# A change to a kernel

A Trainium2 kernel in raw Bass. Each change is traced through the code before it is run; then its result is given, and at the end why.

## The inputs

From the reference program:

~~~python
D_MODEL = 1024
BATCH = 1
SEQ = 256
DEPTH = 1
D_MIX = 512
N_BRANCH = 3
GLA_HEADS = 4
GLA_DK = 64
GLA_DV = 128
GLA_RANK = 16
GLA_TAU = 16.0
GLA_CHUNK = 64
POOL_WINDOWS = (2, 4, 8, 16)
POOL_GROUPS = 4
POOL_GC = D_MIX // POOL_GROUPS
MOBA_HEADS = 8
MOBA_DH = D_MIX // MOBA_HEADS
MOBA_BLOCK = 256
MOBA_TOPK = 3
MOBA_QBLOCK = 128
D_FF = -(-8 * D_MODEL // (3 * 256)) * 256
EPS = 1e-6
NEG = -1e30
IN_SIZES = (GLA_HEADS * GLA_DK, GLA_HEADS * GLA_DK, GLA_HEADS * GLA_DV, GLA_RANK,
            GLA_HEADS * GLA_DV, D_MIX, D_MIX, D_MIX, D_MIX, N_BRANCH * D_MODEL)
D_IN = sum(IN_SIZES)
CHUNK = 64
NEG_BIG = -1e30
HG_HEADS = 8
HG_DK = 128
HG_DV = 128
HG_QK = HG_HEADS * HG_DK
HG_W = HG_HEADS * HG_DV
ML_HEADS = 4
ML_DQK = 128
ML_DV = 256
ML_CONV = 4
ML_QK = ML_HEADS * ML_DQK
ML_W = ML_HEADS * ML_DV
MB_HEADS = 16
MB_P = 64
MB_GROUPS = 4
MB_N = 128
MB_CONV = 4
MB_W = MB_HEADS * MB_P
MB_CONV_DIM = MB_W + 2 * MB_GROUPS * MB_N
D_FF_2 = 2816
FFN_CONV = 3
def setup_inputs(seed=0):
    out = dict(first_inputs(seed))
    for name, value in second_inputs(seed + 1).items():
        if name != "x":
            out[name + "_2"] = value
    return out
def setup_inputs(seed=0):
    import zlib
    import numpy as np
    out = dict(_drawn_inputs(seed))
    spreads = {}
    factors = {'hg_norm_g_2': 7.161,
     'ml_conv_b_2': 8.0,
     'ml_norm_g_2': 7.109,
     'mb_conv_b_2': 6.664,
     'mb_d_2': 4.949,
     'mb_norm_g_2': 3.735,
     'ffn_conv_b_2': 6.475,
     'norm2_g_2': 5.228}
    for name, (base, spread) in spreads.items():
        noise = np.random.default_rng([zlib.crc32(name.encode()), seed]).standard_normal(out[name].shape)
        drawn = base * np.exp(spread * noise) if base else spread * noise
        out[name] = jnp.asarray(drawn.astype(out[name].dtype))
    for name, factor in factors.items():
        out[name] = (out[name] * factor).astype(out[name].dtype)
    return out
~~~

## The kernel

This version passes the check below. Parts that the changes do not touch are left out, as marked.

~~~python
import concourse.bass as bass
from concourse import mybir
from contextlib import ExitStack
import numpy as np
F32 = mybir.dt.float32
F32R = mybir.dt.float32r
I32 = mybir.dt.int32
ACT = mybir.ActivationFunctionType
ALU = mybir.AluOpType
AX = mybir.AxisListType
T = 256
D = 1024
KT = D // 128
FF = 2816
FT = FF // 128
# ... lines 16 to 18 left out
RING = 3
# ... lines 20 to 24 left out
LQ, LK, LV, LO = 32, 36, 40, 24
# ... lines 26 to 33 left out
PAIRS1 = (
    [("B", "copy", GQ, 0.125)] + [("B", "copy", GK, 1.0)]
    + [("B", "copy", GR + 2 * j, 1.0) for j in range(2)]
    + [("A", "copyA", GV + j, 2) for j in range(2)]
    + [("B", "copy", MQ + 2 * j, 0.125) for j in range(2)]
    + [("B", "copy", MK + 2 * j, 1.0) for j in range(2)]
    + [("A", "copyA", MV + j, 2) for j in range(2)]
    + [("B", "copy", PU + 2 * j, 1.0) for j in range(2)]
    + [("B", "tanh", GATE1 + 2 * j, 0.5) for j in range(12)]
    + [("BR1", "mix1", j, 0) for j in range(6)]
    + [("T", "none", j, 0) for j in range(4)]
)
_order = "ooxxoxxoxxxx"
SSD_ORDER = [(what, _order[:n].count(what)) for n, what in enumerate(_order)]
LAST_O = _order.rindex("o")
PAIRS2 = (
    [("B", "copy", at + 2 * j, 1.0) for half in ((0, 1), (2, 3)) for at in (HFG, HQ) for j in half]
# ... lines 51 to 57 stand in the diff
    + [("Y0", "mix2", j, 0) for j in range(4)]
    + [("B", "tanh", GATE2[1] + 2 * j, 0.5) for j in range(4)]
    + [("Y1", "mix2", j, 1) for j in range(4)]
    + [("B", "tanh", GATE2[2] + 2 * j, 0.5) for j in range(4)]
    + [("Y0", "mix2", j, 2) for j in range(4)]
    + [("T", "none", j, 0) for j in range(4)]
)
N1, N2, NF = len(PAIRS1), len(PAIRS2), FT + FT // 2
FFN1 = N1
BLK2 = N1 + NF
FFN2 = BLK2 + N2
NPAIRS = FFN2 + NF
PAIR = dict(enumerate(PAIRS1)) | {BLK2 + n: s for n, s in enumerate(PAIRS2)}
W_GLA, W_MOBA, W_BRANCH, W_OUT = (6, 9), (15, 11), (26, 6), (32, 4)
W_START = (0, 6)
W_HGRN, W_MLSTM, W_SSD, W_BRANCH2, W_OUT2 = (
    (BLK2 + first, n) for first, n in ((0, 27), (27, 13), (40, 20), (60, 4), (64, 4)))
LAST_O_SLOT = BLK2 + 24 + LAST_O
LAST_QK = BLK2 + 19
# ... lines 77 to 84 stand in the diff
for _name, _k in (("norm_mix_pre", KT), ("norm_ffn_pre", KT),
                  ("gla_b_g", 2), ("gla_norm", 1), ("pool_scale", 4), ("norm1_g", KT), ("hg_norm", 1),
                  ("ml_norm", 2), ("mb_d", KT), ("mb_norm", KT), ("norm2_g", KT),
                  ("conv_b", 24), ("conv_w", 96), ("ffn_conv_b", 44), ("ffn_conv_w", 132)):
    COLS[_name] = _n
    _n += _k
NCOLS = _n
CIDENT, CLEVEL = 0, 128
CPAST = CLEVEL + 6 * 32
# ... lines 94 to 121 left out
def program(nc, ctx, stream, xt, cols, consts, masks, g1w, g2w, poolw, rows_w, rows, gains, out):
    def sb(name, shape, dt=F32):
        return ctx.enter_context(nc.sbuf_tensor(name, shape, dt))
    sems = {}
    def S(name):
        if name not in sems:
            sems[name] = ctx.enter_context(nc.semaphore(name))
        return sems[name]
    raw = sb("raw", [128, RING, PW])
    whi = sb("whi", [128, RING, PW], F32R)
    wlo = sb("wlo", [128, RING, PW], F32R)
    X = sb("X", [128, 2, D])
    HF = sb("HF", [128, KT, T])
    XH = sb("XH", [128, KT, T], F32R)
    XL = sb("XL", [128, KT, T], F32R)
    y_at = nc.sbuf_base
    Y = sb("Y", [128, 32, T], F32R)
    U = nc.alloc_sbuf_tensor_at("U", [128, 16, T], F32, offset=y_at + 16 * T * 4)
    P = sb("P", [128, POOL_TILES, T])
    C = sb("C", [128, NCONST])
    CR = sb("CR", [128, 276], F32R)
    PC = sb("PC", [128, NCOLS])
# ... lines 144 to 150 stand in the diff
    LR = R[32:36, 0:6 * T].rearrange("p (a t) -> p a t", a=6)
    DR = R[0:16, 3 * T:7 * T].rearrange("p (a t) -> p a t", a=4)
    G2W, PLW = U[0:16, 4:5, :].rearrange("p a t -> p (a t)"), U[:, 6:8, :].rearrange("p a t -> p (a t)")
    pp = [ctx.enter_context(nc.psum_tensor(f"pp{i}", [128, 512], F32)) for i in range(RING)]
    pm = ctx.enter_context(nc.psum_tensor("pm", [128, 5 * 512], F32))
    arrived = [S(f"weights_arrived{i}") for i in range(RING)]
    hi_ready, lo_ready, pair_done = (S(n) for n in ("hi_ready", "lo_ready", "pair_done"))
    conv_started = S("conv_started")
    ident = C[:, CIDENT:CIDENT + 128]
    def col(name, i=0):
        return PC[:, COLS[name] + i:COLS[name] + i + 1]
# ... lines 162 to 168 left out
    def _(sp):
        def load(p, slot):
            src = stream[p] if isinstance(p, int) else stream[bass.ds(p, 1), :, :].rearrange("a p n -> p (a n)")
            sp.dma_start(raw[:, slot, :], src).then_inc(arrived[slot], 16)
# ... lines 173 to 176 left out
        sp.dma_start(PC[:, :], cols).then_inc(S("cols_loaded"), 16)
# ... lines 178 to 182 left out
        for name, dst, src in (("G1W", G1W, g1w), ("G2W", G2W, g2w), ("PLW", PLW, poolw), ("RW", RW, rows)):
            sp.dma_start(dst[:, :], src).then_inc(S(f"loaded_{name}"), 16)
# ... lines 185 to 196 left out
    def bank(n):
        return pm[:, n * 512:(n + 1) * 512]
    def split_hi(act, p, slot, turn):
# ... lines 200 to 202 left out
        act.activation(whi[:, slot, :], raw[:, slot, :], ACT.Copy).then_inc(hi_ready, 1)
    def split_lo(dve, p, slot):
# ... lines 205 to 207 left out
        dve.tensor_tensor(wlo[:, slot, :], raw[:, slot, :], whi[:, slot, :].bitcast(F32), ALU.subtract).then_inc(lo_ready, 1)
    def first_hi(act):
        act.wait_ge(S("first_arrived"), 16)
        act.activation(whi[:, 0, 0:PW // 2], raw[:, 0, 0:PW // 2], ACT.Copy).then_inc(S("first_hi_ready"), 1)
        act.wait_ge(arrived[0], 16)
        act.activation(whi[:, 0, PW // 2:], raw[:, 0, PW // 2:], ACT.Copy).then_inc(hi_ready, 1)
    def first_lo(dve):
        for ready, done, at in ((S("first_hi_ready"), S("first_lo_ready"), slice(0, PW // 2)), (hi_ready, lo_ready, slice(PW // 2, PW))):
            dve.wait_ge(ready, 1)
            dve.tensor_tensor(wlo[:, 0, at], raw[:, 0, at], whi[:, 0, at].bitcast(F32), ALU.subtract).then_inc(done, 1)
# ... lines 218 to 235 left out
    def pair_matmuls(pe, p, slot, form, rewrite=None):
# ... lines 237 to 242 left out
        if form == "BR1":
            q = p - (FFN1 - 10)
            for g in range(4):
                br = (4 * q + g) % 3
                dst = (pp[slot][:, g * 256:g * 256 + 256] if g < 2
                       else bank(slot)[:, (g - 2) * 256:(g - 2) * 256 + 256])
                for k in range(4):
                    y = [Y[:, 8 * part + br * 4 + k if br < 2 else 16 + 8 * part + k, :] for part in range(2)]
                    at = (g * 4 + k) * 128
                    done = three_passes(pe, dst, [u[:, at:at + 128] for u in w], y, k == 0, k == 3)
# ... lines 253 to 258 left out
        for half in range(2):
            for k in range(KT):
                dst = pp[slot][:, half * 256:half * 256 + 256]
                if form == "A":
                    lhs = [u[:, k, half * 128:half * 128 + 128] for u in x]
                    rhs = [u[:, k * 256:k * 256 + 256] for u in w]
                else:
                    at = k * 256 + half * 128
                    lhs = [u[:, at:at + 128] for u in w]
                    rhs = ([u[:, k, :] for u in x] if x else [Y[:, base + 8 * part + k, :] for part in range(2)])
                done = three_passes(pe, dst, lhs, rhs, k == 0, k == KT - 1)
        done.then_inc(pair_done, 1)
    def out_pair(pe, p, slot, n, rewrite):
        kh, c = divmod(n, 2)
        pe.wait_ge(lo_ready, p + 1)
        if n == 1:
            last = max(x for x in PAIR if x < p - 1)
            who, count = taken(last)
            pe.wait_ge(S(who), count)
# ... lines 278 to 283 left out
            done = token_passes(pe, acc(h, c), slot, k, h, kq * 512, k == 0, k == KT - 1)
            if kh == 1 and kq == 3 and h == 0:
                done.then_inc(S("acc_done"), 1)
        done.then_inc(pair_done, 1)
    def token_passes(pe, dst, slot, k, h, at, first, last):
        t = slice(h * 128, h * 128 + 128)
        pe.matmul(dst, XH[:, k, t], whi[:, slot, at:at + 512], start=first, stop=False, skip_group_check=True)
        pe.matmul(dst, XH[:, k, t], wlo[:, slot, at:at + 512], start=False, stop=False, skip_group_check=True)
        return pe.matmul(dst, XL[:, k, t], whi[:, slot, at:at + 512], start=False, stop=last, skip_group_check=True)
# ... lines 293 to 299 stand in the diff
                           scale=arg).then_inc(S("act_taken"), 1)
        elif kind == "tanh":
            act.activation(P[:, at:at + 2, :], ps[:, :].rearrange("p (a t) -> p a t", a=2), ACT.Tanh,
                           scale=arg).then_inc(S("act_taken"), 1)
# ... lines 304 to 309 stand in the diff
                               bias=col("conv_b", arg + h), scale=col("conv_w", 72 + arg + h)).then_inc(conv_started, 1)
    dve_count = {"conv": 0}
    def evac_dve(dve, p, spec):
        form, kind, at, arg = spec
        ps = pp[p % RING]
        own = (S("dve_taken"), taken(p)[1])
        if kind == "conv":
            dve_count["conv"] += 2
            dve.wait_ge(conv_started, dve_count["conv"])
            before = [None, None]
            for k in (2, 1, 0):
                lag = 3 - k
                for h in range(2):
                    if before[h]:
                        settled(dve, before[h])
                    i = dve.scalar_tensor_tensor(P[:, at + h, lag:], ps[:, h * 256:h * 256 + 256 - lag],
                                                 col("conv_w", 24 * k + arg + h), P[:, at + h, lag:],
                                                 ALU.mult, ALU.add)
                    if (k, h) == (0, 1):
                        i.then_inc(S("dve_taken"), 1)
# ... lines 330 to 333 left out
        elif kind == "mix2":
            dve.wait_ge(pair_done, p + 1)
            g = GATE2[arg] + 2 * at
            flat = ps[:, :].rearrange("p (a t) -> p a t", a=2)
            dst = HF[:, 2 * at:2 * at + 2, :] if arg == 0 else P[:, g:g + 2, :]
            dve.scalar_tensor_tensor(dst, P[:, g:g + 2, :], 1.0, flat, ALU.add, ALU.mult).then_inc(S("dve_taken"), 1)
            if arg:
                dve.wait_ge(*own)
                i = dve.tensor_tensor(HF[:, 2 * at:2 * at + 2, :], HF[:, 2 * at:2 * at + 2, :], P[:, g:g + 2, :], ALU.add)
                if arg == 2:
                    i.then_inc(S("mixed_ready2"), 1)
                else:
                    link(dve, i)
        elif kind == "mix1":
            dve.wait_ge(pair_done, p + 1)
            groups = [divmod(4 * at + g, 3) for g in range(4)]
            for g, (m, br) in enumerate(groups):
                src = (ps[:, g * 256:g * 256 + 256] if g < 2
                       else bank(p % RING)[:, (g - 2) * 256:(g - 2) * 256 + 256])
                gt = GATE1 + 8 * br + m
                i = dve.scalar_tensor_tensor(P[:, gt, :] if br else HF[:, m, :], P[:, gt, :], 1.0, src, ALU.add, ALU.mult)
                if g == 3:
                    i.then_inc(S("dve_taken"), 1)
                else:
                    last = mark(dve, i)
# ... lines 359 to 368 left out
    def wait_evac(eng, p, of=("act_taken", "dve_taken")):
        found = {}
        for x in PAIR:
            if x <= p and taken(x)[0]:
                who, n = taken(x)
                found[who] = n
        for who, n in found.items():
            if who in of:
                eng.wait_ge(S(who), n)
# ... lines 378 to 385 left out
    def link(eng, ins):
        settled(eng, mark(eng, ins))
    class Stream:
# ... lines 389 to 409 left out
        def go(self, n=1):
            for _ in range(n):
                p = self.p
                if p >= self.stop:
                    return
                if self.who == "pe" and PAIR[p][0] == "T":
                    out_pair(self.eng, p, p % RING, PAIR[p][2], self.rewrite)
                elif self.who == "pe":
                    if p - RING in PAIR:
                        who, n = taken(p - RING)
                        self.eng.wait_ge(S(who), n)
                    pair_matmuls(self.eng, p, p % RING, PAIR[p][0], self.rewrite)
                    self.rewrite = None
                else:
                    self.ahead(p)
                    if p > self.first:
                        self.evac(p - 1)
                self.p += 1
        def window(self, first, n, rewrite=None):
# ... lines 429 to 438 left out
    def wait_acc(eng, use, n):
        last = (FFN1, BLK2, FFN2, NPAIRS)[use]
        if use in (0, 2):
            if n % 2:
                eng.wait_ge(pair_done, last if n == 3 else last - 1)
            else:
                eng.wait_ge(S("acc_done"), (0, 2, 5, 7)[use] + n // 2 + 1)
        elif n == 3:
            eng.wait_ge(pair_done, last)
# ... lines 448 to 450 left out
        at = 88 + 10 * (n % 3) + i
        return SC[:, at:at + 1]
    def norm_act(act, n, use=None, loaded=False, updated=None, order=None):
# ... lines 454 to 456 left out
        for i, (h, c) in enumerate(order):
# ... lines 458 to 465 left out
            act.activation(P[:, SQ + 2 * (i % 2):SQ + 2 + 2 * (i % 2), :].rearrange("p a t -> p (a t)"), acc(h, c) if use is not None else chunk(h, c),
                           ACT.Square, accum_out=stat(n, 2 * h + c)).then_inc(S("norm_partial"), 1)
# ... lines 468 to 474 left out
    def norm_bias(dve, n, h, i):
        dve.wait_ge(S("norm_partial"), 4 * n + i + 1)
        dve.tensor_scalar(stat(n, 4 + h), stat(n, 2 * h), 1.0 / D, EPS, ALU.mult, ALU.add).then_inc(S("norm_bias"), 1)
# ... lines 478 to 489 left out
    def post_dve(dve, n, use):
        dve.wait_ge(S("gain_loaded"), 16 * (n // 2 + 1))
        if use == 0:
            first = [post_gain(dve, n, use, 0, 0)]
# ... lines 494 to 500 left out
        else:
            first = [post_gain(dve, n, use, 0, 0)]
# ... lines 503 to 512 left out
    def add_dve(dve, use, h, c):
        wait_acc(dve, use, (ORDER_OUT if use in (0, 2) else ORDER_DOWN).index((h, c)))
        dve.tensor_tensor(chunk(h, c), chunk(h, c), acc(h, c), ALU.add).then_inc(S("x_updated"), 1)
    def diagonal_scale(dve, n, h):
        norm_scale(dve, n, h)
        dve.tensor_scalar(scale_of(h), ident, stat(n, 8 + h), None, ALU.mult).then_inc(S("x_scaled"), 1)
# ... lines 519 to 523 left out
    def last_gain(dve, h, c):
        dve.wait_ge(S("x_updated"), 12 + 2 * h + c + 1)
        dve.tensor_tensor(scaled(h, c), chunk(h, c), words(POST_GAIN[6], c * 512, 512), ALU.mult).then_inc(S("last_gained"), 1)
# ... lines 527 to 529 left out
    def last_scale_act(act, h, c):
        act.wait_ge(S("last_gained"), 2 * h + c + 1)
        act.wait_ge(S("last_scales"), h + 1)
        act.activation(scaled(h, c), scaled(h, c), ACT.Copy, scale=stat(6, 8 + h)).then_inc(S(f"result_ready{h}{c}"), 1)
    def scale_of(h):
        return P[:, 44, h * 128:h * 128 + 128]
    def turn_lo(dve, n, gain):
        for k in range(0, KT, 2):
            dve.wait_ge(S("x_hi"), 4 * rewrites[n] + k // 2 + 1)
            for j in range(k, k + 2):
                i = dve.scalar_tensor_tensor(XL[:, j, :], turned(j), col(gain, j), XH[:, j, :].bitcast(F32), ALU.mult, ALU.subtract)
            i.then_inc(S("x_lo"), 1)
    def gate_words(part, n):
        return Y[:, 3 * part:3 * part + 3, :].rearrange("p a t -> p (a t)")[:, 0:n]
    def gate_hi(act, raw_w, n):
        act.activation(gate_words(0, n), raw_w, ACT.Copy).then_inc(S("gate_w_hi"), 1)
    def gate_lo(dve, raw_w, n, use):
        dve.wait_ge(S("gate_w_hi"), use)
        dve.tensor_tensor(gate_words(1, n), raw_w, gate_words(0, n).bitcast(F32), ALU.subtract).then_inc(S("gate_w_lo"), 1)
    def gate_rows(pe, dst, m, use):
        pe.wait_ge(S("gate_w_lo"), use)
        for k in range(KT):
            w = [gate_words(part, KT * m)[:, k * m:k * m + m] for part in range(2)]
            i = three_passes(pe, dst, w, (XH[:, k, :], XL[:, k, :]), k == 0, k == KT - 1)
# ... lines 554 to 559 left out
    IDLE_PASSES = {0: (RF, 384, 18), 1: (CR, 256, 27), 2: (CR, 256, 27), 3: (CR, 256, 8)}
    def turn_pe(pe, r):
        if r == 0:
            pe.wait_ge(S("scalars_set"), 5)
        elif r == 1:
# ... lines 565 to 572 left out
    def turn_act(act, n, r, gain):
        for j in range(KT):
            if j % 2 == 0:
                act.wait_ge(S("x_turned"), 4 * r + j // 2 + 1)
            i = act.activation(XH[:, j, :], turned(j), ACT.Identity, scale=col(gain, j))
            if j % 2:
                i.then_inc(S("x_hi"), 1)
    def load_sqrt(act):
        link(act, act.activation(SC[:, 123:124], SC[:, 125:126], ACT.Sqrt))
    rewrites = {0: 0, 2: 2, 4: 3, 5: 5}
    mixes = {1: 1, 2: 4}
    def lo_part(dve, base, k, scale=1.0):
        dve.wait_ge(S("x_hi"), base + k // 2 + 1)
        dve.scalar_tensor_tensor(XL[:, k:k + 2, :], HF[:, k:k + 2, :], scale, XH[:, k:k + 2, :].bitcast(F32),
                                 ALU.mult, ALU.subtract).then_inc(S("x_lo"), 1)
    def mix_act(act, b, k):
# ... lines 589 to 606 stand in the diff
        return C[:, CHEAD + 15 - h:CHEAD + 15 - h + m]
    def row_sel(rows, h, n=128, at=0):
        return C[at:at + rows, CIDENT + at + h:CIDENT + at + h + 1].to_broadcast([rows, n])
    def gated(r):
        if r == 0:
            return dict(nt=2, hp=2, dk=64, q=P[:, GQ:GQ + 2, :], k=P[:, GK:GK + 2, :], b=HF[:, 0:2, :], d=HF[:, 2:4, :],
                        z=(HF[:, 4:6, :], HF[:, 6:8, :]), s=HF[:, 4:6, :], l=HF[:, 2:4, :], A=34, o=GQ, r=GR, v=lambda v, h: words(GV + 2 * v, h * 128, 128),
                        scale=1.0 / 16, y=0, gain="gla_norm")
        h0 = 4 * (r - 1)
        return dict(nt=4, hp=1, dk=128, q=P[:, HQ + h0:HQ + h0 + 4, :], k=P[:, HK:HK + 4, :] if r == 1 else U[:, 6:10, :], b=P[:, HFG + h0:HFG + h0 + 4, :],
                    d=HF[:, 0:4, :], z=(HF[:, 4:8, :], U[:, 10:14, :]), s=HF[:, 4:8, :] if r == 1 else P[:, LQ:LQ + 4, :],
                    l=HF[:, 0:4, :] if r == 1 else P[:, LK:LK + 4, :], A=None, o=HQ + h0, r=HG + h0,
                    v=lambda v, h: words(HI + 4 * v, (h0 + h) * 128, 128), scale=1.0, y=h0, gain="hg_norm")
# ... lines 620 to 622 left out
        at = score_slot(g, h) * 384
# ... lines 624 to 627 left out
    def gated_a(g):
        return words(g["A"], 0, 1536) if g["A"] is not None else U[:, 0:6, :].rearrange("p a t -> p (a t)")
    def level_mask(n, dt):
        at = CLEVEL + FINE.index(n) * 32
        m = C[:, at:at + 32]
        return (m.bitcast(dt) if dt != F32 else m).unsqueeze(1).unsqueeze(1).to_broadcast([128, 4, 2, 32])
    def diagonal(r):
        return (P[:, 40, :] if r == 0 else U[:, 14, :]).rearrange("p (h u t) -> p h u t", h=4, u=2)
    def scores(r, n):
        w = 128 if n in (1, 2) else 64
        if r == 0:
            at = 1024 * (n % 2)
            return pm[:, at:at + 1024].rearrange("p (h t) -> p h t", h=4)[:, :, 0:w]
# ... lines 641 to 643 left out
    def spread_diagonal(eng, copy, r, blocks):
        A = gated_a(gated(r)).rearrange("p (h j t) -> p h j t", h=4, j=3)
        for j in blocks:
            at = slice(32 * j, 32 * j + 32)
            copy(A[at, :, 0::2, at], diagonal(r)[at, :, :, :]).then_inc(S("diagonal_spread"), 1)
# ... lines 649 to 722 left out
    def gated_tanh_act(act, r):
        g = gated(r)
        act.activation(g["s"], g["q"], ACT.Tanh, scale=0.5).then_inc(S("hg_tanh"), 1)
        act.activation(g["k"], g["b"], ACT.Tanh, scale=0.5).then_inc(S("hg_tanh"), 1)
    def gated_log_act(act, r):
# ... lines 728 to 730 left out
        act.activation(z, z, ACT.Ln, bias=one).then_inc(S("gate_log"), 1)
    def gated_act(act, r, st):
        def exponentials(n, r=r):
# ... lines 734 to 739 left out
            act.activation(z[:, :, half:], d[:, :, half:], ACT.Exp, scale=g["scale"]).then_inc(S("gated_exp"), 1)
            act.activation(z[:, :, :half], d[:, :, :half], ACT.Exp, scale=-g["scale"]).then_inc(S("gated_exp"), 1)
        g = gated(r)
        A = gated_a(g).rearrange("p (h j t) -> p h j t", h=4, j=3)
# ... lines 744 to 769 left out
        act.activation(GD(g), P[:, g["r"]:g["r"] + 4, :], ACT.Tanh, scale=0.5).then_inc(S("gated_r_tanh"), 1)
# ... lines 771 to 779 left out
        act.activation(SC[:, 72:80], SC[:, 72:80], ACT.Sqrt, bias=eps4, scale=4.0 / 128).then_inc(S("gated_rms"), 1)
# ... lines 781 to 790 left out
        act.activation(Y[:, g["y"]:g["y"] + 4, :], P[:, g["o"]:g["o"] + 4, :], ACT.Copy).then_inc(S("gated_y_hi"), 1)
# ... lines 792 to 819 left out
    def gated_dve(dve, r, st):
# ... lines 821 to 837 left out
        def differences(n, g=g):
            half = LEVELS[n]
            b, d = blocks(g["b"], half), blocks(g["d"], half)
            dve.tensor_tensor(d, b, b[:, :, half - 1:half].to_broadcast(list(b.shape)), ALU.subtract).then_inc(S("gated_diff_ready"), 1)
# ... lines 842 to 874 left out
        dve.tensor_reduce(SC[:, 72:80], by_head(HF[:, 4:8, :].rearrange("p a t -> p (a t)")), AX.X, ALU.add).then_inc(S("gated_sums"), 1)
# ... lines 876 to 881 left out
        if r == 2:
            for b in range(2):
                dve.wait_ge(S("lm_tanh"), b + 1)
                x = P[:, LQ + 4 * b:LQ + 4 * b + 4, :]
                dve.scalar_tensor_tensor(x, HF[:, 4 * b:4 * b + 4, :], 1.0, x, ALU.add, ALU.mult).then_inc(S("lm_silu"), 1)
# ... lines 887 to 931 left out
    def moba_act(act, st):
        for n in range(10):
            if n < 8:
                p = probs(n)
                for u in range(2):
                    at = slice(0, 128) if u == 0 else slice(128, 384)
                    act.wait_ge(S("moba_max"), 2 * n + u + 1)
                    act.activation(p[:, at], p[:, at], ACT.Exp, bias=SC[:, 72 + 2 * n + u:73 + 2 * n + u],
                                   accum_out=SC[:, 88 + 2 * n + u:89 + 2 * n + u]).then_inc(S("moba_exp"), 1)
            st.go(1)
            if 1 <= n < 9:
# ... lines 943 to 946 left out
                act.activation(turned_probs(h), bank(2)[:, 0:384], ACT.Copy).then_inc(S("moba_turned_copied"), 1)
# ... lines 948 to 955 left out
    def pool_dve(dve, g):
        u = P[:, PU + g, :]
        s = u
        for n in range(g + 1):
            dst = P[:, g, :] if n % 2 == 0 else P[:, 7, :]
# ... lines 961 to 965 left out
        dve.scalar_tensor_tensor(u, s, 1.0 / (2 << g), u, ALU.mult, ALU.subtract).then_inc(S("pool_p"), 1)
        dve.wait_ge(S("pool_p"), g + 1)
    def moba_dve(dve, st):
        for n in range(10):
            if n < 8:
# ... lines 971 to 974 left out
                dve.scalar_tensor_tensor(p, C[:, CPAST:CPAST + 384], 2.0 ** -(n + 1), bank(n % 2)[:, 0:384],
                                         ALU.mult, ALU.add).then_inc(S("moba_biased"), 1)
# ... lines 977 to 990 left out
        for b in range(2):
            dve.wait_ge(S("moba_y_hi"), b + 1)
            dve.tensor_tensor(Y[:, 24 + 2 * b:26 + 2 * b, :], bank(3 + b).rearrange("p (a t) -> p a t", a=2),
                              Y[:, 16 + 2 * b:18 + 2 * b, :].bitcast(F32), ALU.subtract).then_inc(S("y1_ready"), 1)
        for g in range(4):
            dve.wait_ge(S("pool_y_hi"), 2 * (g // 2) + 2)
            dve.scalar_tensor_tensor(Y[:, 12 + g, :], pm[:, g * 256:g * 256 + 256], col("pool_scale", g),
                                     Y[:, 4 + g, :].bitcast(F32), ALU.mult, ALU.subtract).then_inc(S("y1_ready"), 1)
# ... lines 999 to 1010 left out
    def rows_act(act, st):
# ... lines 1012 to 1018 left out
        link(act, act.activation(LR[:, 4, :], LR[:, 4, :], ACT.Exp))
        link(act, act.activation(DR[:, 3, :], DR[:, 3, :], ACT.Exp))
        act.activation(LR[:, 4, :], LR[:, 4, :], ACT.Ln, bias=one[32:36]).then_inc(S("rows_log"), 1)
        act.activation(DR[:, 3, :], DR[:, 3, :], ACT.Ln, bias=one[0:16]).then_inc(S("rows_log"), 1)
        st.go(1)
    def columns_act(act):
        act.wait_ge(S("columns_ready"), 1)
        act.activation(SC[:, 0:8], bank(3)[:, 0:8], ACT.Copy).then_inc(S("columns_copied"), 1)
        act.activation(SC[:, 8:72], bank(4)[:, 0:64], ACT.Copy).then_inc(S("columns_copied"), 1)
        act.activation(SC[:, 112:120], bank(3)[:, 8:16], ACT.Exp, scale=-1.0).then_inc(S("exp_minus_m"), 1)
    def spreads_act(act):
        act.wait_ge(S("rows_negated"), 1)
        for (hi, lo), src in SPREADS:
            for to, frm in SPREAD_COLUMNS:
                act.activation(RF[hi, to], src[:, frm], ACT.Copy).then_inc(S("spread_hi"), 1)
    def spreads_dve(dve):
        for n, ((hi, lo), src) in enumerate(SPREADS):
            for u, (to, frm) in enumerate(SPREAD_COLUMNS):
                dve.wait_ge(S("spread_hi"), 2 * n + u + 1)
                dve.tensor_tensor(RF[lo, to], src[:, frm], RF[hi, to].bitcast(F32), ALU.subtract).then_inc(S("spread_lo"), 1)
    def rows_dve(dve, st):
# ... lines 1040 to 1044 left out
        link(dve, dve.scalar_tensor_tensor(LR[:, 4, :], LR[:, 1, :], 0.0, LR[:, 4, :], ALU.min, ALU.subtract))
        link(dve, dve.tensor_tensor_scan(LR[:, 1, :], one[32:36].to_broadcast([4, 256]), LR[:, 4, :], 0.0, ALU.mult, ALU.add))
        link(dve, dve.tensor_tensor(LR[:, 2, :], LR[:, 0, :], LR[:, 1, :], ALU.subtract))
        zero = ident[32:36, 0:1].to_broadcast([4, 256])
        link(dve, dve.tensor_tensor_scan(LR[:, 3, :], LR[:, 2, :], zero, 0.0, ALU.max, ALU.add))
        link(dve, dve.tensor_tensor(LR[:, 5, :], LR[:, 1, :], LR[:, 3, :], ALU.add))
        link(dve, dve.scalar_tensor_tensor(DR[:, 0, :], DR[:, 0, :], 0.0, DR[:, 3, :], ALU.max, ALU.add))
        link(dve, dve.tensor_scalar(DR[:, 3, :], DR[:, 0, :], RW[0:16, 4:5], -1.0, ALU.mult, ALU.mult))
        dve.tensor_tensor_scan(DR[:, 1, :], one[0:16].to_broadcast([16, 256]), DR[:, 3, :], 0.0, ALU.mult, ALU.add).then_inc(S("rows_ready"), 1)
        dve.tensor_scalar(LR[:, 3, :], LR[:, 3, :], -1.0, None, ALU.mult).then_inc(S("rows_negated"), 1)
        dve.wait_ge(S("rows_ready"), 1)
        dve.wait_ge(S("rows_negated"), 1)
        st.go(1)
    SPREADS = (((slice(32, 36), slice(96, 100)), LR[:, 3, :]), ((slice(0, 16), slice(64, 80)), DR[:, 1, :]))
    SPREAD_COLUMNS = ((slice(0, 256), slice(0, 256)), (slice(256, 384), slice(128, 256)))
    def spread_row(pe, dst, n, last):
# ... lines 1061 to 1066 stand in the diff
                if h == 0:
                    pe.wait_ge(S("lm_silu"), 2)
                    pe.wait_ge(S("columns_copied"), 2)
                    pe.wait_ge(S("spread_lo"), 4)
                else:
                    pe.wait_ge(S("lm_w"), 2 * h)
                q, k = P[:, LQ + h, :], P[:, LK + h, :]
                pe.matmul(bank(0)[:, 0:256], k[:, 0:128], q, start=True, stop=True)
                pe.matmul(bank(0)[:, 256:384], k[:, 128:256], q[:, 128:256], start=True, stop=True)
                spread_row(pe, bank(1), 16 + h, False)
                for at in (0, 256):
                    i = pe.matmul(bank(1)[:, at:at + 128], CR[:, 0:128], CR[:, 128:256], start=False, stop=at == 256, skip_group_check=True)
                i.then_inc(S("lm_scores"), 1)
                st.go(1)
# ... lines 1081 to 1107 stand in the diff
        wait_evac(act, X_SLOT[last], ("dve_taken",))
        act.activation(U[:, temp:temp + 4, :], P[:, at:at + 4, :], ACT.Tanh, scale=0.5).then_inc(S("mb_tanh"), 1)
    def silu_dve(dve, n):
        at, temp, _ = SILU[n]
        x = P[:, at:at + 4, :]
        dve.wait_ge(S("mb_tanh"), n + 1)
        dve.scalar_tensor_tensor(x, U[:, temp:temp + 4, :], 1.0, x, ALU.add, ALU.mult).then_inc(S("mb_silu"), 1)
    def mlstm_act(act, st):
        def exponentials(h):
# ... lines 1117 to 1123 stand in the diff
        def copies(h):
# ... lines 1125 to 1135 stand in the diff
        exponentials(1)
        st.go(1)
        for h in range(2):
            copies(h)
            st.go(1)
            exponentials(h + 2)
            st.go(1)
        silu_act(act, 0)
        silu_act(act, 1)
# ... lines 1145 to 1156 stand in the diff
            act.wait_ge(S("lm_y"), b + 1)
            act.activation(Y[:, 16 + 4 * b:20 + 4 * b, :], HF[:, 4 * b:4 * b + 4, :], ACT.Copy).then_inc(S("lm_y_hi"), 1)
            st.go(1)
    def mlstm_dve(dve, st):
        def weights(h):
            e, w = words(EW, (h % 2) * 384, 384), words(EW, 768 + (h % 2) * 384, 384)
            if h >= 2:
                dve.wait_ge(S("lm_h"), h - 1)
            for v in range(2):
# ... lines 1166 to 1225 stand in the diff
                              ALU.subtract).then_inc(S("lm_y_done"), 1)
    TMP, CB, MW = 24, 48, 8
    def cb_words(g):
        return words(CB, g * 384, 384) if g < 3 else words(MW, 1536, 384)
    def decayed(h):
        return words(MW, (h % 4) * 384, 384)
    def ssd_pe(pe, st):
        pe.wait_ge(S("mb_silu"), 4)
        for g in range(4):
# ... lines 1235 to 1239 left out
        for n in range(4):
# ... lines 1241 to 1243 left out
            for j in range(4):
                i = pe.transpose(bank(2 + n % 2)[:, j * 128:j * 128 + 128], P[:, XS + 4 * q + j, v * 128:v * 128 + 128], ident)
            i.then_inc(S("mb_xtp"), 1)
        pe.wait_ge(S("mb_cb"), 4)
        for h in range(17):
# ... lines 1249 to 1253 left out
            if h and h % 2 == 0:
# ... lines 1255 to 1260 left out
                for v in range(2):
                    for n in (h - 2, h - 1):
                        o = bank(2 + pair % 2)[64 * (n % 2):64 * (n % 2) + 64, 128 * v:256]
                        i = pe.matmul(o, words(TMP + 4 * v, n * 64, 64), decayed(n)[:, 256 * v:256 + 128 * v],
# ... lines 1265 to 1277 left out
    def ssd_act(act, st):
        st.go(1)
        for g in range(4):
            act.wait_ge(S("mb_bc"), g + 1)
            act.activation(cb_words(g), bank(g % 2)[:, 0:384], ACT.Copy, scale=0.25).then_inc(S("mb_cb"), 1)
        act.wait_ge(S("mb_silu"), 4)
        for n in range(4):
            v, q = divmod(n, 2)
            act.wait_ge(S("mb_xtp"), n + 1)
            act.activation(words(TMP, v * 1024 + q * 512, 512), bank(2 + n % 2), ACT.Copy).then_inc(S("mb_xt"), 1)
        for h in range(16):
# ... lines 1289 to 1297 left out
            act.activation(e, e, ACT.Exp, scale=-1.0).then_inc(S("mb_exp"), 1)
            st.go(1 if h else 0)
            if h < 2:
                act.wait_ge(S("lm_y_done"), 2)
                act.activation(HF[:, 4 * h:4 * h + 4, :], P[:, XZ + 4 * h:XZ + 4 * h + 4, :], ACT.Tanh, scale=0.5).then_inc(S("mb_ztanh"), 1)
        st.go(1)
        for b in range(2):
            act.wait_ge(S("mb_u"), b + 1)
            act.activation(P[:, TMP + 4 * b:TMP + 4 * b + 4, :], P[:, XS + 4 * b:XS + 4 * b + 4, :], ACT.Square).then_inc(S("mb_squares"), 1)
        load_sqrt(act)
        act.wait_ge(S("mb_sums"), 1)
        act.activation(SM[0:4, 0:256], bank(4)[0:4, 0:256], ACT.Sqrt, bias=eps16[0:4], scale=1.0 / 256).then_inc(S("mb_rms"), 1)
        st.go(2)
        act.wait_ge(pair_done, Y0_READ)
        for b in range(2):
            act.wait_ge(S("mb_yn"), b + 1)
            act.activation(Y[:, 4 * b:4 * b + 4, :], P[:, XS + 4 * b:XS + 4 * b + 4, :], ACT.Copy).then_inc(S("mb_y_hi"), 1)
    def ssd_dve(dve, st):
# ... lines 1316 to 1321 left out
        for h in range(17):
# ... lines 1323 to 1332 left out
            if h in (1, 2):
# ... lines 1334 to 1336 left out
                dve.scalar_tensor_tensor(x, HF[:, 4 * b:4 * b + 4, :], 1.0, x, ALU.add, ALU.mult).then_inc(S("mb_zsilu"), 1)
            if h and h % 2 == 0:
# ... lines 1339 to 1341 left out
                dve.scalar_tensor_tensor(x, x, col("mb_d", t), bank(2 + t % 2)[:, 0:256], ALU.mult, ALU.add).then_inc(S("mb_y"), 1)
# ... lines 1343 to 1347 left out
        for b in range(2):
            at = TMP + 4 * b
            dve.wait_ge(S("mb_squares"), b + 1)
            dve.tensor_tensor(P[:, at:at + 4:2, :], P[:, at:at + 4:2, :], P[:, at + 1:at + 4:2, :], ALU.add).then_inc(S("mb_squares_added"), 1)
# ... lines 1352 to 1356 left out
        dve.tensor_tensor(RF[64:68, 0:256], rsqrt, RF[0:4, 0:256].bitcast(F32), ALU.subtract).then_inc(S("mb_rsqrt"), 1)
# ... lines 1358 to 1368 left out
        for b in range(2):
            dve.wait_ge(S("mb_y_hi"), b + 1)
            dve.tensor_tensor(Y[:, 8 + 4 * b:12 + 4 * b, :], P[:, XS + 4 * b:XS + 4 * b + 4, :], Y[:, 4 * b:4 * b + 4, :].bitcast(F32),
                              ALU.subtract).then_inc(S("mb_y_done"), 1)
# ... lines 1373 to 1386 left out
    def down_pe(pe, b, p, slot, j, parity):
        pe.wait_ge(lo_ready, p + 1)
        first = isinstance(j, int) and j == 0
        last = isinstance(j, int) and j == FT // 2 - 1
# ... lines 1391 to 1433 left out
    def act_turn(act, b, p, slot, turn, prev, late):
        if prev is not None:
# ... lines 1436 to 1440 left out
            if b == 0:
                act.activation(th, gate, ACT.Tanh, scale=0.5).then_inc(S("up_tanh"), 1)
            else:
                act.activation(cg, gate, ACT.Identity, bias=fcol("ffn_conv_b", g), scale=fcol("ffn_conv_w", g + 88)).then_inc(S("up_conv"), 1)
                act.activation(cu, value, ACT.Identity, bias=fcol("ffn_conv_b", g + 22), scale=fcol("ffn_conv_w", g + 110)).then_inc(S("up_conv"), 1)
        if turn is not None:
            split_hi(act, p + 2, slot, turn)
        if prev is not None:
            if b:
                act.wait_ge(S("up_taps"), 3 * g + 3)
                act.activation(th, cg, ACT.Tanh, scale=0.5).then_inc(S("up_tanh"), 1)
            act.wait_ge(S("up_product"), n)
            act.activation(Y[:, par, :], pr, ACT.Copy).then_inc(S("hidden_hi"), 1)
    def dve_turn(dve, b, p, slot, turn, prev, late):
# ... lines 1455 to 1476 left out
        if prev is not None:
# ... lines 1478 to 1480 left out
            dve.scalar_tensor_tensor(pr, th, 1.0, cg if b else gate, ALU.add, ALU.mult).then_inc(S("up_gated"), 1)
# ... lines 1482 to 1507 left out
        st = Stream(pe, "pe")
# ... lines 1509 to 1537 left out
        st.p = BLK2
# ... lines 1539 to 1567 left out
    def _(act):
        st = Stream(act, "act")
# ... lines 1570 to 1581 left out
        act.activation(CR[:, 0:128], ident, ACT.Copy).then_inc(S("ident_rounded"), 1)
        st.go(2)
        act.wait_ge(S("g1_ready"), 1)
        act.activation(SM[0:16, 0:256], bank(4)[0:16, 0:256], ACT.Copy).then_inc(S("g1_copied"), 1)
# ... lines 1586 to 1602 left out
        act.activation(CR[:, 128:256], P[:, MASKS, 0:128], ACT.Copy).then_inc(S("masks_rounded"), 1)
        act.activation(CR[:, 256:276], C[:, CSEL:CSEL + 20], ACT.Copy).then_inc(S("masks_rounded"), 1)
# ... lines 1605 to 1613 left out
        act.dma_start(words(ROWS_W, 0, KT * 68), rows_w).then_inc(S("rows_w_loaded"), 16)
        act.dma_start(words(POST_GAIN[1], 0, D), gains[0]).then_inc(S("gain_loaded"), 16)
# ... lines 1616 to 1620 left out
        act.dma_start(words(POST_GAIN[3], 0, D), gains[1]).then_inc(S("gain_loaded"), 16)
# ... lines 1622 to 1626 left out
        st.p = BLK2
# ... lines 1628 to 1665 left out
        act.dma_start(words(POST_GAIN[6], 0, D), gains[2]).then_inc(S("gain_loaded"), 16)
# ... lines 1667 to 1670 left out
    def _(dve):
        st = Stream(dve, "dve")
        for n, v in ((127, EPS), (126, 4 * EPS), (125, 1.0), (124, 16 * EPS)):
            dve.memset(SC[:, n:n + 1], v).then_inc(S("scalars_set"), 1)
# ... lines 1675 to 1722 left out
        st.p = BLK2
# ... lines 1724 to 1789 left out
def weight_stream(i):
# ... lines 1791 to 1813 left out
    def ffn(gate, up, down):
        def one(g):
# ... lines 1816 to 1842 left out
def channel_columns(i):
    def cols(v):
# ... lines 1845 to 1883 left out
~~~

## The check

Each version is built for the chip and then run in the instruction-level simulator with its race detector on. The run must end, and the outputs must be finite and agree with the reference within bounds. A version can fail by a data race, a semaphore race, a deadlock, NaN or inf, wrong values, a read of memory that it has not written, or a refusal by the build. The simulator fills memory that was never written with NaN and refuses most reads of bytes that still belong to an earlier tile.

## Change 1, to the kernel above

~~~diff
--- before.py
+++ after.py
@@ -51,7 +51,7 @@
     + [("A", "copyA", at + j, 4) if at == HI else ("B", "copy", at + 2 * j, 1.0)
        for half in ((0, 1), (2, 3)) for at in (HI, HG) for j in half]
     + [("B", "conv", LQ + 2 * j, 2 * j) for j in range(4)]
-    + [("A", "copyA", LV + j, 4) for j in range(4)]
+    + [("A", "copyV", LV, j) for j in range(4)]
     + [("B", "conv", XS + 2 * j, 8 + 2 * j) if what == "x" else ("B", "tanh", LO + 2 * j, 0.5) for what, j in SSD_ORDER]
     + [("B", "copy", XZ + 2 * j, 1.0) for j in range(4)]
     + [("B", "tanh", GATE2[0] + 2 * j, 0.5) for j in range(4)]
@@ -77,8 +77,8 @@
 X_SLOT = [BLK2 + 24 + n for n, what in enumerate(_order) if what == "x"]
 Y0_READ = W_SSD[0] + 8
 def taken(p):
-    who = {"copy": "act_taken", "tanh": "act_taken", "copyA": "act_taken", "none": None}.get(PAIR[p][1], "dve_taken")
-    act = ("copy", "tanh", "copyA")
+    who = {"copy": "act_taken", "tanh": "act_taken", "copyA": "act_taken", "copyV": "act_taken", "none": None}.get(PAIR[p][1], "dve_taken")
+    act = ("copy", "tanh", "copyA", "copyV")
     return who, sum((PAIR[x][1] in act) == (who == "act_taken") for x in PAIR if x <= p and PAIR[x][1] != "none")
 COLS = {}
 _n = 0
@@ -144,7 +144,6 @@
     G1W = sb("G1W", [128, KT * 16])
     RW = sb("RW", [68, 8])
     SC = sb("SC", [128, 128])
-    SR = sb("SR", [128, 16], F32R)
     R = sb("R", [36, 7 * T])
     RF = sb("RF", [128, 384], F32R)
     SM = R[0:16, 0:3 * T]
@@ -293,7 +292,7 @@
     def evac_act(act, p, spec):
         form, kind, at, arg = spec
         ps = pp[p % RING]
-        if kind in ("copy", "tanh", "copyA", "conv"):
+        if kind in ("copy", "tanh", "copyA", "copyV", "conv"):
             act.wait_ge(pair_done, p + 1)
         if kind == "copy":
             act.activation(P[:, at:at + 2, :], ps[:, :].rearrange("p (a t) -> p a t", a=2), ACT.Copy,
@@ -304,6 +303,8 @@
         elif kind == "copyA":
             act.activation(P[:, at:at + arg + 1:arg, :], ps[:, :].rearrange("p (a t) -> p a t", a=2),
                            ACT.Copy).then_inc(S("act_taken"), 1)
+        elif kind == "copyV":
+            act.activation(mlstm_values()[:, arg::4, 0:256], ps[:, :].rearrange("p (a t) -> p a t", a=2), ACT.Copy).then_inc(S("act_taken"), 1)
         elif kind == "conv":
             for h in range(2):
                 act.activation(P[:, at + h, :], ps[:, h * 256:h * 256 + 256], ACT.Identity,
@@ -589,18 +590,6 @@
         act.wait_ge(S(f"mixed_ready{b}"), k + 2 if b == 1 else k // 2 + 1)
         act.activation(XH[:, k:k + 2, :], HF[:, k:k + 2, :], ACT.Copy, scale=0.5).then_inc(S("x_hi"), 1)
     eps1, eps4, one, eps16 = (SC[:, 127:128], SC[:, 126:127], SC[:, 125:126], SC[:, 124:125])
-    def token_sum(pe, dst, tile, u, first=True, last=True):
-        return pe.matmul(dst, tile[:, u * 128:u * 128 + 128], one, start=first, stop=last, skip_group_check=True)
-    def spread_columns(pe, dst, cols):
-        for u in range(2):
-            for part in range(2):
-                at = 8 * part + cols[u]
-                i = pe.matmul(dst[:, u * 128:u * 128 + 128], SR[:, at:at + 1].to_broadcast([128, 128]), CR[:, 0:128],
-                              start=part == 0, stop=part == 1)
-        return i
-    def round_columns(dve, src):
-        link(dve, dve.tensor_copy(SR[:, 0:8], src))
-        return dve.tensor_tensor(SR[:, 8:16], src, SR[:, 0:8].bitcast(F32), ALU.subtract)
     def words(tile, start, n):
         return P[:, :, :].rearrange("p a t -> p (a t)")[:, tile * T + start:tile * T + start + n]
     def head_of(m, h):
@@ -1061,6 +1050,10 @@
         sel = CR[:, 256 + n:257 + n].to_broadcast([128, 128])
         return pe.matmul(dst[:, 0:384], sel, RF[:, :], start=True, stop=last, skip_group_check=True)
     EW = 16
+    def mlstm_values():
+        return words(LV, 0, 8 * 257).rearrange("p (n w) -> p n w", n=8)
+    def mlstm_out():
+        return pm[:, 3 * 512:5 * 512].rearrange("p (u d) -> p u d", u=2)
     def mlstm_pe(pe, st):
         for h in range(5):
             if h < 4:
@@ -1081,27 +1074,26 @@
             if h:
                 n = h - 1
                 w = words(EW, 768 + (n % 2) * 384, 384)
-                pe.wait_ge(S("lm_w_added"), n + 1)
-                if n >= 2:
-                    pe.wait_ge(S("lm_h_copied"), 2 * (n - 1))
-                token_sum(pe, bank(2)[:, n:n + 1], w[:, 0:256], 0)
-                token_sum(pe, bank(2)[:, 4 + n:5 + n], words(EW, (n % 2) * 384, 128), 0)
-                for j in range(2):
-                    o = bank(3 + n % 2)[:, j * 256:j * 256 + 256]
-                    at = n * 256 + j * 128
-                    pe.matmul(o, words(LV, at, 128), w[:, 0:256], start=True, stop=False)
-                    i = pe.matmul(o[:, 128:256], words(LV + 4, at, 128), w[:, 256:384], start=False, stop=True)
-                i.then_inc(S("lm_h"), 1)
+                v = [mlstm_values()[:, n, :], mlstm_values()[:, 4 + n, :]]
+                o = [mlstm_out()[:, u, 0:257] for u in range(2)]
+                pe.wait_ge(S("lm_w"), 2 * n + 2)
+                pe.wait_ge(S("lm_ones"), 1)
+                if n:
+                    pe.wait_ge(S("lm_h_copied"), 4 * n)
+                pe.matmul(o[0], w[:, 0:128], v[0], start=True, stop=True)
+                pe.matmul(o[1], w[:, 128:256], v[0], start=True, stop=False)
+                pe.matmul(o[1], w[:, 256:384], v[1], start=False, stop=True).then_inc(S("lm_h"), 1)
                 st.go(1)
-                pe.wait_ge(S("lm_squares_added"), n + 1)
+        st.go(1)
+        for h in range(4):
+            if h % 2 == 0:
+                pe.wait_ge(S("lm_h_scaled"), h // 2 + 1)
+            for j in range(2):
                 for u in range(2):
-                    i = token_sum(pe, bank(2)[:, 8 + 4 * u + n:9 + 4 * u + n], P[:, EW + 6, :], u)
-                i.then_inc(S("lm_sums"), 1)
-        st.go(1)
-        pe.wait_ge(S("lm_comb"), 1)
-        for h in range(4):
-            i = spread_columns(pe, pm[:, h * 256:h * 256 + 256], (h, 4 + h))
-        i.then_inc(S("lm_spread"), 1)
+                    at = (2 * h + j) * 256 + u * 128
+                    i = pe.transpose(pm[:, at:at + 128], HF[:, 2 * h + u, j * 128:j * 128 + 128], ident)
+            if h % 2:
+                i.then_inc(S("lm_turned"), 1)
     SILU = ((XS, 0, 1), (XS + 4, 4, 3), (XB, 8, 5), (XC, 12, 7))
     def silu_act(act, n):
         at, temp, last = SILU[n]
@@ -1117,7 +1109,7 @@
             e = words(EW, (h % 2) * 384, 384)
             act.wait_ge(S("lm_scores"), h + 1)
             if h >= 2:
-                act.wait_ge(S("lm_w_added"), h - 1)
+                act.wait_ge(S("lm_w"), 2 * (h - 1))
             for v in range(2):
                 at = slice(0, 256) if v == 0 else slice(256, 384)
                 act.activation(e[:, at], bank(1)[:, at], ACT.Exp, bias=SC[:, v * 4 + h:v * 4 + h + 1]).then_inc(S("lm_exp"), 1)
@@ -1125,11 +1117,17 @@
             act.wait_ge(S("lm_h"), h + 1)
             if h == 0:
                 act.wait_ge(S("lm_silu"), 2)
-            else:
-                act.wait_ge(S("lm_sums"), h)
-            o = bank(3 + h % 2).rearrange("p (a t) -> p a t", a=2)
-            act.activation(HF[:, 2 * h:2 * h + 2, :], o, ACT.Copy).then_inc(S("lm_h_copied"), 1)
-            act.activation(P[:, EW + 6:EW + 8, :], o, ACT.Square).then_inc(S("lm_h_copied"), 1)
+            o = mlstm_out()
+            act.activation(HF[:, 2 * h:2 * h + 2, :], o[:, :, 0:256], ACT.Copy).then_inc(S("lm_h_copied"), 1)
+            act.activation(SC[:, 88 + h:93 + h:4], o[:, :, 256], ACT.Copy).then_inc(S("lm_h_copied"), 1)
+            for u in range(2):
+                act.activation(P[:, EW + 6 + u, :], o[:, u, 0:256], ACT.Square, accum_out=SC[:, 96 + 4 * u + h:97 + 4 * u + h])\
+                   .then_inc(S("lm_h_copied"), 1)
+        def gains(b):
+            act.wait_ge(S("lm_turned"), b + 1)
+            t = pm[:, b * 1024:b * 1024 + 1024].rearrange("p (a t) -> p a t", a=4)
+            for j in range(2):
+                act.activation(HF[:, 4 * b + j:4 * b + 4:2, :], t[:, j::2, :], ACT.Copy, scale=col("ml_norm", j)).then_inc(S("lm_gained"), 1)
         st.go(1)
         exponentials(0)
         st.go(1)
@@ -1145,12 +1143,14 @@
         copies(2)
         st.go(1)
         copies(3)
-        st.go(1)
-        silu_act(act, 2)
         load_sqrt(act)
         act.wait_ge(S("lm_ms"), 1)
         act.activation(SC[:, 96:104], SC[:, 96:104], ACT.Sqrt, bias=eps4, scale=4.0 / 256).then_inc(S("lm_rms"), 1)
+        st.go(1)
+        silu_act(act, 2)
         st.go(max(LAST_O_SLOT + 2, W_MLSTM[0] + 10) - st.p)
+        gains(0)
+        gains(1)
         silu_act(act, 3)
         st.go(1)
         for b in range(2):
@@ -1166,60 +1166,47 @@
                 at = slice(0, 256) if v == 0 else slice(256, 384)
                 dve.wait_ge(S("lm_exp"), 2 * h + v + 1)
                 dve.scalar_tensor_tensor(w[:, at], bank(0)[:, at], 0.25 * 128 ** -0.5, e[:, at], ALU.mult, ALU.mult).then_inc(S("lm_w"), 1)
-            dve.wait_ge(S("lm_w"), 2 * h + 2)
-            dve.tensor_tensor(e[:, 0:128], w[:, 128:256], w[:, 256:384], ALU.add).then_inc(S("lm_w_added"), 1)
-        def squares(h):
-            dve.wait_ge(S("lm_h_copied"), 2 * h + 2)
-            dve.tensor_tensor(P[:, EW + 6, :], P[:, EW + 6, :], P[:, EW + 7, :], ALU.add).then_inc(S("lm_squares_added"), 1)
+        ones = mlstm_values()[:, :, 256:257]
+        dve.memset(ones, 1.0).then_inc(S("lm_ones"), 1)
         st.go(1)
         weights(0)
         st.go(1)
         weights(1)
         for h in (2, 3):
-            st.go(1)
-            squares(h - 2)
-            st.go(1)
+            st.go(2)
             weights(h)
         st.go(1)
         silu_dve(dve, 0)
         silu_dve(dve, 1)
-        squares(2)
-        st.go(1)
-        squares(3)
-        st.go(1)
-        dve.wait_ge(S("lm_sums"), 4)
+        st.go(1)
+        dve.wait_ge(S("lm_h_copied"), 16)
         dve.wait_ge(S("exp_minus_m"), 1)
         a, b, c = SC[:, 88:96], SC[:, 96:104], SC[:, 104:112]
-        link(dve, dve.tensor_copy(a, bank(2)[:, 0:8]))
         link(dve, dve.scalar_tensor_tensor(a, a, -1.0, a, ALU.mult, ALU.max))
         link(dve, dve.tensor_tensor(a, a, SC[:, 112:120], ALU.max))
         link(dve, dve.reciprocal(a, a))
-        link(dve, dve.tensor_tensor(b, bank(2)[:, 8:16], a, ALU.mult))
+        link(dve, dve.tensor_tensor(b, b, a, ALU.mult))
         dve.tensor_tensor(b, b, a, ALU.mult).then_inc(S("lm_ms"), 1)
         dve.wait_ge(S("lm_rms"), 1)
         link(dve, dve.reciprocal(c, b))
         link(dve, dve.tensor_tensor(c, c, a, ALU.mult))
-        round_columns(dve, c).then_inc(S("lm_comb"), 1)
+        by_token = c.rearrange("p (u h) -> p h u", u=2)
+        for b in range(2):
+            t = HF[:, 4 * b:4 * b + 4, :].rearrange("p (h u) d -> p h u d", h=2)
+            dve.tensor_tensor(t, t, by_token[:, 2 * b:2 * b + 2, :].unsqueeze(3).to_broadcast([128, 2, 2, 256]), ALU.mult).then_inc(S("lm_h_scaled"), 1)
+        st.go(1)
         silu_dve(dve, 2)
         st.go(1)
-        dve.wait_ge(S("lm_spread"), 1)
         wait_evac(dve, LAST_O_SLOT, ("act_taken",))
-        def normed(h):
-            for j in range(2):
-                t = HF[:, 2 * h + j, :]
-                link(dve, dve.scalar_tensor_tensor(t, t, col("ml_norm", j), pm[:, h * 256:h * 256 + 256], ALU.mult, ALU.mult))
         def opened(b):
             t = HF[:, 4 * b:4 * b + 4, :]
+            dve.wait_ge(S("lm_gained"), 2 * b + 2)
             dve.scalar_tensor_tensor(t, P[:, LO + 4 * b:LO + 4 * b + 4, :], 1.0, t, ALU.add, ALU.mult).then_inc(S("lm_y"), 1)
-        normed(0)
-        normed(1)
+        opened(0)
+        opened(1)
         silu_dve(dve, 3)
-        opened(0)
-        st.go(1)
-        normed(2)
-        normed(3)
-        opened(1)
-        st.go(1)
+        st.go(2)
+        dve.wait_ge(S("mb_silu"), 4)
         for b in range(2):
             dve.wait_ge(S("lm_y_hi"), b + 1)
             dve.tensor_tensor(Y[:, 24 + 4 * b:28 + 4 * b, :], HF[:, 4 * b:4 * b + 4, :], Y[:, 16 + 4 * b:20 + 4 * b, :].bitcast(F32),
~~~

### Trace

1. The diff in order.
   - PAIRS2: the four LV pairs become `("A","copyV",LV,j)`.
   - `taken`: copyV joins the ACT kinds.
   - `SR` is dropped.
   - `evac_act`: copyV writes `mlstm_values()[:, arg::4, 0:256]`.
   - `token_sum`, `spread_columns` and `round_columns` are dropped.
   - `mlstm_values` (8 x 257 words from tile 40) and `mlstm_out` (banks 3 and 4) are new.
   - `mlstm_pe`: token-major matmuls, then transposes into banks 0-3; semaphores lm_w, lm_ones, lm_h_copied, lm_h_scaled, lm_turned.
   - `mlstm_act`: new wait in `exponentials`, new `copies`, new `gains`; the sqrt moves ahead of a `go` and of silu 2.
   - `mlstm_dve`: memset of ones, no squares or added weights, scaling by token, `opened` after lm_gained, a wait on mb_silu.

2. Value layout. Form A gives token half a of 256 channels. The old destination was tiles LV+j and LV+j+4. The new one is rows n=j and n=j+4, so `arg::4` over 8 rows picks two, and the shapes [128,2,256] agree. Row 7 covers words 1799..2054, with its one at 2055. Eight tiles hold 2048 words, so words 0..7 of tile 48 are also used. P reaches beyond that, since `CB = 48` and `cb_words(2)` ends at word 1152 of that area, in tile 52. Is tile 48 live at slot 23 or later? The later owner `cb_words(0)` is written after mb_bc, whose producer waits mb_silu 4, long after the value reads. The HGRN tile bases are in left-out lines, so an earlier tenant cannot be settled. No printed line puts one there.

3. `taken` counts. copyV is in both the map and the `act` tuple, so the numbering matches copyA's and the increments stay one per pair.

4. Who writes the ones? `dve.memset(ones, 1.0).then_inc(S("lm_ones"), 1)` covers column 256 of all rows. copyV touches columns 0:256 only, so neither overwrites the other. PE waits `lm_ones` 1. The values themselves precede lm_exp on ACT, which DVE waits on before lm_w, which PE waits on.

5. PE matmuls, n=0: `w[:,0:128]` against row 0 gives queries 0-127; `w[:,128:256]` with row 0, then `w[:,256:384]` with row 4, give queries 128-255. That is the causal split of the old code. The output is 257 fp32 words in one 512-word bank, one group open per bank, and the start on bank 4 clears only bank 4. Column 256 is the old token sum. n=3 waits lm_w 8 and lm_h_copied 12; `copies` increments four times a head, so 4n is head n-1 complete.

6. Could `exp_minus_m`, which reads `bank(3)[:, 8:16]`, still run when n=0 writes bank 3? PE's `columns_copied` 2 does not cover it. However lm_w 2 follows lm_exp 2, issued later on ACT, which the Trainium skill's PSUM page calls strict FIFO, with engine increments firing at completion. That closes it.

7. Reuse of e and w. `exponentials(2)` waits lm_w 2, the last DVE read of e for head 0. `weights(2)` waits lm_h 1, the last PE read of w for head 0. Bank 1 for head h is rewritten after `lm_w` 2h. For h=3 these are 4, 2 and 6. All close. The squares' junk tiles 22 and 23 are rewritten after lm_h, which itself waited lm_h_copied.

8. Columns. `SC[:, 88+h:93+h:4]` gives 88+h and 92+h; for h=3, 91 and 95. `accum_out` is 96+4u+h. So a is 88:96 and b is 96:104, index 4u+h, as the old bank-2 columns and `SC[:,112:120]`. DVE waits lm_h_copied 16. Each arithmetic step is linked; lm_ms and lm_rms bracket the square root. `by_token` turns 4u+h into (h,u), and the broadcast is [128,2,2,256], three free dims, matching t. Since c is linked, the scaling reads finished data.

9. Transposes. Source `HF[2h+u, j*128..]` is tokens by channels; destination `(2h+j)*256+u*128` is channels by tokens. The last is 1920..2047, bank 3. Bank 3 was read by copies(3), covered by lm_h_scaled behind lm_h_copied 16. Banks 0 and 1 were last read by weights(3) and exponentials(3), covered by lm_w 8. No transpose crosses a bank, and fp32 output is legal.

10. `gains(0)` reads banks 0-1 while PE may still fill 2-3: different banks. It writes HF tiles j and j+2, with `t[:, j::2]` the same heads and channel half, so `ml_norm` j fits. lm_turned 1 comes after h=1, when all reads of HF 0-3 are done. `opened(b)` waits 2b+2, i.e. 2 and 4.

11. Deadlock, by `go` counts. PE has 9 in both versions. DVE has 12 in both: 1+1+4+1+1+1+1+2. ACT: seven, copies(2), one, copies(3), now lm_ms, then one, then the computed `go`. At copies(3) ACT has evacuated slot 33. PE has issued slot 33 before its h=4 part, which needs only weights(3) and copies(2). DVE's eighth `go` evacuates slot 33, using conv_started from ACT's eighth, then reaches lm_h_copied 16 and gives lm_ms. ACT answers lm_rms. PE's slot 35 follows h=4 and slot 36 the next `go`; both precede its lm_h_scaled wait. ACT and DVE then evacuate 34 and 35 without needing slot 36. `gains` follows, then silu_act(3), which needs dve_taken for slot 35, already evacuated before `opened(0)`. No cycle is found.

12. U aliases Y[16:32]. DVE's silu 3 reads U[12:16] = Y[28:32], which the later subtract overwrites. With the `normed` links gone, this would be an unordered same-engine reuse; the added `dve.wait_ge(S("mb_silu"), 4)` closes it. ACT's Y[16:24] writes come after lm_y, later on DVE than silus 0 and 1. Bank reuse by SSD waits mb_silu 4, and silu 3 on DVE follows `opened(1)`, hence lm_gained 4; so all `gains` reads of banks 0-3 are over.

13. Removed helpers: no printed line still uses SR, token_sum or round_columns. Left-out lines cannot be checked. SBUF shrinks by 64 bytes.

14. Weighing: no printed line fails. The riskiest access is the eight-word spill into tile 48, whose later owner is ordered by mb_silu and mb_bc; an earlier tenant is unseen. Next is the Y/U reuse, closed by the mb_silu wait. The forecast is a pass.

Verdict before the run: it passes the check (chance of passing: 83 in 100).

### Result

The version passed the check. It also gave the right result on a Trainium2 chip.

## Why change 1 passed

A near version failed with a data race:

~~~text
RaceCondition: Single-core race (core 0)
WRITE(Y) without proper synchronization with prior op READ(U_49) which is DVE instruction #624, but this WRITE is only synchronized with DVE instructions through #623.
Prior Instruction I-10623 : DVE TensorScalarPtr wait:S[mb_tanh]>=4 out=[dt.float32@P_set+3072:[[13568, 128], [1, 1024]]] in=[dt.float32@U_49_set+3072:[[4096, 128], [1, 1024]], 1, dt.float32@P_set+3072:[[13568, 128], [1, 1024]]] op0=AluOpType.add reverse0=False op1=AluOpType.mult reverse1=False apply_transpose=False is_tensor_scalar_addr=False is_scalar_tensor_tensor=True is_tensor_tensor_scan=False negate_second_output=False  update:S[mb_silu]++1
[cut]
~~~

From that version to this one:

~~~diff
--- before.py
+++ after.py
@@ -145,5 +145,4 @@
     RW = sb("RW", [68, 8])
     SC = sb("SC", [128, 128])
-    SR = sb("SR", [128, 16], F32R)
     R = sb("R", [36, 7 * T])
     RF = sb("RF", [128, 384], F32R)
@@ -592,16 +591,4 @@
         act.activation(XH[:, k:k + 2, :], HF[:, k:k + 2, :], ACT.Copy, scale=0.5).then_inc(S("x_hi"), 1)
     eps1, eps4, one, eps16 = (SC[:, 127:128], SC[:, 126:127], SC[:, 125:126], SC[:, 124:125])
-    def token_sum(pe, dst, tile, u, first=True, last=True):
-        return pe.matmul(dst, tile[:, u * 128:u * 128 + 128], one, start=first, stop=last, skip_group_check=True)
-    def spread_columns(pe, dst, cols):
-        for u in range(2):
-            for part in range(2):
-                at = 8 * part + cols[u]
-                i = pe.matmul(dst[:, u * 128:u * 128 + 128], SR[:, at:at + 1].to_broadcast([128, 128]), CR[:, 0:128],
-                              start=part == 0, stop=part == 1)
-        return i
-    def round_columns(dve, src):
-        link(dve, dve.tensor_copy(SR[:, 0:8], src))
-        return dve.tensor_tensor(SR[:, 8:16], src, SR[:, 0:8].bitcast(F32), ALU.subtract)
     def words(tile, start, n):
         return P[:, :, :].rearrange("p a t -> p (a t)")[:, tile * T + start:tile * T + start + n]
@@ -1220,4 +1207,5 @@
         silu_dve(dve, 3)
         st.go(2)
+        dve.wait_ge(S("mb_silu"), 4)
         for b in range(2):
             dve.wait_ge(S("lm_y_hi"), b + 1)
~~~

The place most easily broken is the overlay of U on Y: `offset=y_at + 16 * T * 4` puts U's tile 0 on Y's tile 16. `silu_dve(dve, 3)` reads `U[:, temp:temp + 4, :]` with temp 12, which is U[12:16] and so Y[28:32]. The later subtract writes `Y[:, 24 + 4 * b:28 + 4 * b, :]`; with b=1 that is Y[28:32].

Both run on VectorE. The Trainium skill's VectorE page says the pipeline drain does not make same-engine read-after-write safe without a semaphore; the checker applies its ordering to this write-after-read too.

Before the change, `silu_dve(dve, 3)` was followed by `opened(0)`, and by `normed(2)` and `normed(3)`, whose operations are linked, so later waits covered it. The change puts `opened(0)` and `opened(1)` ahead of it. The lm_y and lm_y_hi waits then cover only what precedes it.

`dve.wait_ge(S("mb_silu"), 4)` waits on that very read. The near version lacks the line, and its message names the read: U from element 3072, which is 12 x 256 and so tile 12, `wait:S[mb_tanh]>=4`, `update:S[mb_silu]++1`, instruction #624, with Y's write synchronised only through #623. The writer is cut from the message; the b=1 subtract is likely. The removal of SR and the helpers has no part in it.

The trace in hindsight. The forecast was right. Step 12 decided it: it names U[12:16] = Y[28:32], the lost `normed` links and the added wait, and the near version's message confirms that wait is needed. The counts of step 2 hold: 8 x 257 is 2056, eight words more than eight tiles, and `cb_words(2)` spans words 768 to 1151, so it ends before word 1152, in tile 52. The pass settles the open doubts on tile 48's earlier tenant and on unseen uses of the dropped helpers, both of which rested on left-out lines.

To carry over. When a change to a kernel with aliased buffers reorders or removes linked operations on one engine, check that each last read through one name still has a semaphore wait before the write through the other name.
